# A change to a kernel

A Trainium2 kernel in Tile. Each change is traced through the code before it is run; then its result is given, and at the end why.

## The inputs

From the reference program:

~~~python
D_MODEL = 1024
BATCH = 1
SEQ = 512
DEPTH = 1
HEAD_DIM = 64
FOX_HEADS = 8
FOX_WIDTH = FOX_HEADS * HEAD_DIM
DIFF_HEADS = 4
DIFF_QK_WIDTH = DIFF_HEADS * 2 * HEAD_DIM
DIFF_V_DIM = 2 * HEAD_DIM
DIFF_V_WIDTH = DIFF_HEADS * DIFF_V_DIM
IN_WIDTH = 3 * FOX_WIDTH + FOX_HEADS + 2 * DIFF_QK_WIDTH + DIFF_V_WIDTH + 2 * D_MODEL
MEM_LEN = 256
CROSS_HEADS = 4
CROSS_WIDTH = CROSS_HEADS * HEAD_DIM
N_GROUPS = 4
EXPERTS_PER_GROUP = 8
N_EXPERTS = N_GROUPS * EXPERTS_PER_GROUP
TOP_K = 2
D_FF_EXPERT = 512
MOE_BLOCK = 256
Q_BLOCK = 128
ROPE_THETA = 10000.0
NORM_EPS = 1e-6
SUBLN_EPS = 1e-5
FGATE_BIAS_INIT = 3.0
kernel_name = 'hybrid_fox_diffattn_hmoe_block'
~~~

The reference program's inputs, by name, type and shape:

~~~text
x: float32 [1, 512, 1024]
mem: float32 [1, 256, 1024]
positions: int32 [1, 512]
g_mix: float32 [1, 1024]
w_in: float32 [1, 1024, 5128]
b_fgate: float32 [1, 8]
w_branch_a: float32 [1, 512, 1024]
w_branch_b: float32 [1, 512, 1024]
w_out: float32 [1, 1024, 1024]
lambda_q1: float32 [1, 64]
lambda_k1: float32 [1, 64]
lambda_q2: float32 [1, 64]
lambda_k2: float32 [1, 64]
g_diff_sub: float32 [1, 128]
g_cross: float32 [1, 1024]
g_mem: float32 [1, 1024]
w_cq: float32 [1, 1024, 256]
w_ckv: float32 [1, 1024, 512]
w_co: float32 [1, 256, 1024]
g_ffn: float32 [1, 1024]
w_group: float32 [1, 1024, 4]
b_group: float32 [1, 4]
w_expert: float32 [1, 1024, 32]
b_expert: float32 [1, 32]
w_exp_gate: float32 [1, 32, 1024, 512]
w_exp_up: float32 [1, 32, 1024, 512]
w_exp_down: float32 [1, 32, 512, 1024]
g_final: float32 [1024]
~~~

## The kernel

This version passes the check below. Parts that the changes do not touch are left out, as marked.

~~~python
import math
from contextlib import ExitStack
from fractions import Fraction
import concourse.bass as bass
import concourse.tile as tile
from concourse import mybir
from concourse.bass import ds
from concourse._compat import with_exitstack
F32 = mybir.dt.float32
F32R = mybir.dt.float32r
BF = mybir.dt.bfloat16
I32 = mybir.dt.int32
AF = mybir.ActivationFunctionType
OP = mybir.AluOpType
AX = mybir.AxisListType
P = 128
D = 1024
S = 512
NT = S // P
KD = D // P
MEM = 256
NE = 32
CAP = 64
QUAD = 4
NEG = -1.0e30
NPG = 18
NLD = 3
NPG2 = 4
RING = 15
EARLY = {10: "Z", 11: "Y"}
FF = 512
LAM0 = 0.8 - 0.6 * math.exp(-0.0)
@with_exitstack
def tile_hybrid_block(
    ctx: ExitStack,
    tc: tile.TileContext,
    x, mem, w_branch_a, w_branch_b, w_out, g_mem, w_cq, w_ckv, w_co, x_t, w_inp, small_a, small_b, small_c, w_gu, w_dn, out,
):
    nc = tc.nc
    V, A, PE, G = nc.vector, nc.scalar, nc.tensor, nc.gpsimd
    cp = ctx.enter_context(tc.tile_pool(name="cp", bufs=1))
    pgp = ctx.enter_context(tc.tile_pool(name="pgp", bufs=NPG))
    ps = ctx.enter_context(tc.tile_pool(name="ps", bufs=1, space=bass.MemoryType.PSUM))
    ctx.enter_context(tc.manual_schedule())
    wstack, cstack = ExitStack(), ExitStack()
    c2 = cstack.enter_context(tc.tile_pool(name="c2", bufs=1, side="right"))
    c1 = wstack.enter_context(tc.tile_pool(name="c1", bufs=1))
    wk = wstack.enter_context(tc.tile_pool(name="wk", bufs=2))
    def page(shape, dt, name):
        return pgp.tile(list(shape), dt, name=name, tag="pg")
    bufs = {"w": 7, "pt": 5, "xn": 3, "tiny": 32, "ld": NLD}
    def work(shape, dt, name, tag="w"):
        return wk.tile(list(shape), dt, name=name, tag=tag, bufs=bufs[tag])
    def half(shape, dt, name):
        return work(shape, dt, name, "pt")
    def big(name, shape=(P, D), dt=F32, tag="xn"):
        return work(shape, dt, name, tag)
    def tiny(shape, name, dt=F32):
        return work(shape, dt, name, "tiny")
    def bank(name, tag):
        return ps.tile([P, 512], F32, name=name, tag=tag, bufs={"a": 2, "s": 4, "y": 2}[tag])
    def bcast(ap, n):
        return bass.AP(tensor=ap.tensor, offset=ap.offset, ap=[[0, P], [1, n]])
    xv = x[0].rearrange("(t p) d -> p t d", p=P)
    X = [page([P, 2, D], F32, f"x{i}") for i in range(2)]
    def xt(t):
        return X[t // 2][:, t % 2]
    def gvec(src, name, tag="xn"):
        t = big(name, tag=tag)
        nc.sync.dma_start(t, bcast(src, D))
        return t
    sma = c1.tile([P, 409], F32, name="sma")
    nc.scalar.dma_start(sma, small_a)
    gm, gcc, bf, invf, gsub = (sma[:, a:b] for a, b in ((0, 8), (8, 16), (16, 24), (24, 56), (376, 377)))
    lamv = sma[:, 56:312].rearrange("p (i c) -> p i c", c=64)
    lg_r = sma[:, 312:376].rearrange("p (k c) -> p k c", c=8)
    pos_i = sma[:, 377:381].bitcast(I32)
    A.preload_act_table_set("natural_log_exp_and_others")
    XT = []
    def xt_load(t):
        XT.append(big(f"xT{t}", (P, KD, P)))
        nc.sync.dma_start(XT[t].rearrange("p k s -> p (k s)"), x_t[t])
    xt_load(0)
    class Stream:
        def __init__(self):
            self.spec, self.raw, self.hl = [], {}, {}
            self.loaded = self.done = self.next = 0
            self.lazy = False
            self.pool = set(range(12, 64)) - {57, 59}
            self.scale, self.new, self.land, self.ahead = {}, {}, {}, {}
        def add(self, src, k, n):
            self.spec.append((src, k, n))
            return len(self.spec) - 1
        def load(self, upto):
            while self.loaded < min(upto, 2 * len(self.spec), self.done + self.ahead.get(self.loaded // 2, NLD)):
                i, j = divmod(self.loaded, 2)
                src, k, n = self.spec[i]
                sl = slice(j * k // 2, (j + 1) * k // 2)
                if i in self.land:
                    if j == 0:
                        self.land[i] = page([P, k, n], F32, f"wr{i}")
                    raw = self.land[i][:, sl]
                else:
                    raw = work([P, k // 2, n], F32, f"wr{i}{j}", "ld")
                self.raw[self.loaded] = raw
                nc.sync.dma_start(raw, src[:, sl])
                if i in self.scale:
                    G.tensor_tensor(raw, raw, self.scale[i][:, sl, None].to_broadcast([P, k // 2, n]), op=OP.mult)
                self.loaded += 1
        def split(self, upto):
            while self.done < min(upto, 2 * len(self.spec)):
                i, j = divmod(self.done, 2)
                self.load(self.done + 1)
                _, k, n = self.spec[i]
                if j == 0:
                    self.hl[i] = [self.new.get((i, u), page)([P, k, n], F32R, f"w{u}{i}") for u in "hl"]
                hi, lo = self.hl[i]
                sl = slice(j * k // 2, (j + 1) * k // 2)
                split(hi[:, sl], lo[:, sl], self.raw[self.done], G if self.done in self.pool else V)
                self.done += 1
                self.load(self.done + 4)
        def use(self, i, j=0):
            self.split(2 * i + 1 + j)
            self.next = 2 * i + 3 + j
            if not self.lazy:
                self.more()
            return self.hl[i]
        def more(self):
            self.split(self.next)
    def split(hi, lo, src, E=V):
        A.activation(hi, src, AF.Copy)
        E.tensor_tensor(lo, src, hi.bitcast(F32), op=OP.subtract)
    W = Stream()
    def wcols(col):
        return W.add(w_inp[(col - 8 * (col > 1536)) // 256].rearrange("p (k n) -> p k n", k=KD), KD, 256)
    c_fv = [0, 0]
    c_fq, c_fk, c_dq, c_dk, c_dv = [0, 0], [0, 0], [0, 0], [0, 0], [0, 0]
    c_fv[0] = wcols(1024)
    c_fq[0] = wcols(0)
    c_fk[0] = wcols(512)
    c_fv[1] = wcols(1280)
    c_fq[1] = wcols(256)
    c_fk[1] = wcols(768)
    c_dq[0] = wcols(1544)
    c_dk[0] = wcols(2056)
    c_dv[0] = wcols(2568)
    c_dq[1] = wcols(1800)
    c_dk[1] = wcols(2312)
    c_dv[1] = wcols(2824)
    W.load(2)
    xt_load(1)
    nc.sync.dma_start(X[0], xv[:, 0:2])
    xt_load(2)
    W.load(3)
    jp = c1.tile([P, P], F32, name="jp")
    G.iota(jp, pattern=[[1, P]], base=0, channel_multiplier=-1, allow_small_or_imprecise_dtypes=True)
    identf = cp.tile([P, P], F32, name="identf")
    V.tensor_scalar(identf, jp, 0.0, None, op0=OP.is_equal)
    epsd = cp.tile([P, 1], F32, name="epsd")
    G.memset(epsd, 1e-6)
    onesf = c1.tile([P, P], F32, name="onesf")
    G.memset(onesf, 1.0)
    onesb = c2.tile([P, P], BF, name="onesb")
    G.memset(onesb, 1.0)
    smc = cp.tile([P, 2 * KD], F32, name="smc")
    gfc, gfn = smc[:, 0:KD], smc[:, KD:2 * KD]
    smb = c2.tile([P, KD * 36 + 36], F32, name="smb")
    wr = smb[:, 0:KD * 36].rearrange("p (k c) -> p k c", c=36)
    br = smb[:, KD * 36:]
    rT = c1.tile([P, NT], F32, name="rT")
    RT = c1.tile([P, S], F32, name="RT")
# ... lines 172 to 186 left out
    def newton(yf, v, name, y2=None):
        t = tiny([P, 1], f"{name}_t")
        V.scalar_tensor_tensor(t, yf, v, yf, op0=OP.mult, op1=OP.mult)
        V.tensor_scalar(t, t, -0.5, 1.5, op0=OP.mult, op1=OP.add)
        y2 = tiny([P, 1], f"{name}_z") if y2 is None else y2
        V.tensor_tensor(y2, yf, t, op=OP.mult)
        return y2
# ... lines 194 to 212 left out
    def t4(dst, src, n=4):
        for j in range(n):
            PE.transpose(dst[:, j * P:(j + 1) * P], src[:, j * P:(j + 1) * P], identf)
    def mm3(o, lh, ll, rh, rl, first, last):
        PE.matmul(o, lh, rh, start=first, stop=False)
        PE.matmul(o, lh, rl, start=False, stop=False)
        PE.matmul(o, ll, rh, start=False, stop=last)
    def gemm(o, nk, lh, ll, rh, rl):
        for k in range(nk):
            mm3(o, lh(k), ll(k), rh(k), rl(k), k == 0, k == nk - 1)
    HH = [page([P, 4, S], F32R, f"hh{q}") for q in range(2)]
    HL = [page([P, 4, S], F32R, f"hl{q}") for q in range(2)]
    def hk(H, k, sl=slice(0, S)):
        return H[k // 4][:, k % 4, sl]
    fv = page([P, NT, 512], F32, "fv")
    def nat_unit(chunk, t, dst, d0, name, nt=1, tag="a"):
        wh, wl = W.use(chunk, t // 2)
        o = bank(f"{name}p{t}", tag)
        for i in range(nt):
            sl = slice((t + i) * P, (t + i + 1) * P)
            gemm(o[:, 256 * i:256 * i + 256], KD, lambda k: hk(HH, k, sl), lambda k: hk(HL, k, sl),
                 lambda k: wh[:, k, :], lambda k: wl[:, k, :])
        def evac():
            for i in range(nt):
                A.activation(dst[:, t + i, d0:d0 + 256], o[:, 256 * i:256 * i + 256], AF.Copy, scale=rT[:, t + i:t + i + 1])
        return evac
    def t_unit(chunk, j, evac, name):
        wh, wl = W.use(chunk, j)
        o = bank(f"{name}p{j}", "a")
        sl = slice(j * P, (j + 1) * P)
        gemm(o, KD, lambda k: wh[:, k, sl], lambda k: wl[:, k, sl], lambda k: hk(HH, k), lambda k: hk(HL, k))
        return lambda: evac(j, o)
    def h_split(t, qs=(0, 1)):
        sl = slice(t * P, (t + 1) * P)
        for q in qs:
            split(HH[q][:, :, sl], HL[q][:, :, sl], XT[t][:, 4 * q:4 * q + 4])
    def h_gain(t, E, k0=0, n=KD):
        v = XT[t][:, k0:k0 + n]
        E.tensor_tensor(v, v, gm[:, k0:k0 + n, None].to_broadcast([P, n, P]), op=OP.mult)
    def h_stat(t):
        rms_stat(xt(t), f"nx{t}", out=rT[:, t:t + 1])
# ... lines 254 to 256 left out
    W.lazy = True
# ... lines 258 to 264 left out
    for t in range(NT):
        evs.append(nat_unit(c_fv[0], t, fv, 0, "fv0", tag="as"[t // 2]))
        if t + 1 < NT:
            h_split(t + 1)
# ... lines 269 to 283 left out
    W.lazy = False
    lg = c1.tile([P, KD, 16], F32R, name="lg")
# ... lines 286 to 299 left out
    def fox_unit(c, w, j):
        if c not in fqk:
            fqk[c] = [page([P, 2, 2, S], F32R, f"fqk{c}{u}") for u in "hl"]
        h, l = (t[:, w, j] for t in fqk[c])
        sc = 0.125 if w == 0 else 1.0
        def evac(j, o):
            v = work([P, S], F32, f"fn{w}{c}{j}")
            V.tensor_tensor(v, o, RT, op=OP.mult)
            A.activation(h, v, AF.Copy, scale=sc)
            V.scalar_tensor_tensor(l, v, sc, h.bitcast(F32), op0=OP.mult, op1=OP.subtract)
        return t_unit((c_fq, c_fk)[w][c], j, evac, f"f{'qk'[w]}{c}")
# ... lines 311 to 328 left out
    trif = c1.tile([P, P], F32, name="trif")
    V.tensor_scalar(trif, jp, 0.0, None, op0=OP.is_ge)
    identb = c1.tile([P, P], BF, name="identb")
    V.tensor_scalar(identb, jp, 0.0, None, op0=OP.is_equal)
    maskb = c1.tile([P, P], BF, name="maskb")
    V.tensor_scalar(maskb, jp, 0.0, NEG, op0=OP.is_gt, op1=OP.mult)
    ltb = c2.tile([P, P], BF, name="ltb")
    V.tensor_scalar(ltb, jp, 0.0, None, op0=OP.is_ge)
    cT = big("cT", (64, S), F32R)
    jm = c1.tile([64, 8], F32, name="jm")
    G.iota(jm, pattern=[[-1, 8]], base=0, channel_multiplier=1, allow_small_or_imprecise_dtypes=True)
    jm2 = c1.tile([64, 8], F32, name="jm2")
    V.tensor_scalar(jm2, jm, 0.0, -1.0, op0=OP.is_equal, op1=OP.mult)
    V.tensor_scalar(jm, jm, 32.0, -1.0, op0=OP.is_equal, op1=OP.mult)
    sel8 = c1.tile([64, 8], F32R, name="sel8")
# ... lines 344 to 351 left out
    cq = c1.tile([P, NT, 8], F32, name="cq")
# ... lines 353 to 361 left out
    def cut(v, nbits):
        m, e = math.frexp(v)
        s = 2.0 ** (nbits - e)
        return math.floor(v * s) / s
    rot = {}
    def scratch(i):
        return rot["sc"][:, i].rearrange("p (t f) -> p t f", f=32)
    def rotary_angles():
# ... lines 370 to 377 left out
        MAGIC = 1.5 * 2.0 ** 23
# ... lines 379 to 400 left out
        def horner(coefs, r):
            G.tensor_scalar(r, z2, coefs[-1], coefs[-2], op0=OP.mult, op1=OP.add)
            for c in reversed(coefs[:-2]):
                G.tensor_tensor(r, r, z2, op=OP.mult)
                G.tensor_scalar(r, r, c, None, op0=OP.add)
            return r
# ... lines 407 to 419 left out
    def rotary_spread():
        r = big("rot", (P, 2, S))
        for i, nm in enumerate("cs"):
            pt = bank("pt4" + nm, "s")
            t4(pt, rot["d4" + nm].rearrange("p t a b -> p (t a b)"))
            V.tensor_tensor(r[:, i], pt, RT, op=OP.mult)
        rot["cos"], rot["sin"] = r[:, 0], r[:, 1]
    lam = c1.tile([P, 1], F32, name="lam")
    gs8 = c1.tile([P, 1], F32, name="gs8")
    def lam_calc():
        V.tensor_scalar(gs8, gsub, 1.0 - LAM0, None, op0=OP.mult)
        es = []
        for i in range(2):
            lj = work([P, 64], F32, f"lj{i}")
            l = tiny([P, 1], f"l{i}")
            V.tensor_tensor_reduce(lj, lamv[:, 2 * i], lamv[:, 2 * i + 1], 1.0, 0.0, OP.mult, OP.add, l)
            e = tiny([P, 1], f"e{i}")
            A.activation(e, l, AF.Exp)
            es.append(e)
        V.scalar_tensor_tensor(lam, es[0], LAM0, es[1], op0=OP.add, op1=OP.subtract)
    YAH = page([P, 4, S], F32R, "yah")
    YAL = page([P, 4, S], F32R, "yal")
    def qk_mm(banks, rows, d, j, q0, n):
        for u, w in ((0, 0), (0, 1), (1, 0)):
            for o, r0 in zip(banks, rows):
                r = slice(r0, r0 + 64)
                PE.matmul(o[:, 0:n], d[u][r, 0, j, q0:q0 + P], d[w][r, 1, j, 0:n], start=(u + w == 0), stop=False)
    class Fox:
        state = {}
        def __init__(self, pr, b):
            self.pr, self.b, self.n = pr, b, (b + 1) * P
        def prep(self):
            st = Fox.state[self.pr] = {"cb": big(f"cb{self.pr}", (P, 2, S))}
            for i in range(2):
                o = bank(f"cbp{self.pr}{i}", "s")
                h = 2 * self.pr + i
                PE.matmul(o, sel8[:, h:h + 1].to_broadcast([64, P]), cT, start=True, stop=True)
                A.activation(st["cb"][:, i, :], o, AF.Copy)
        def scores(self):
            pr, b, n = self.pr, self.b, self.n
            d = fqk[pr // 2]
            self.banks = [bank(f"sf{pr}{b}{i}", "s") for i in range(2)]
            qk_mm(self.banks, [0, 64], d, pr % 2, b * P, n)
            for i in range(2):
                PE.matmul(self.banks[i][:, b * P:n], identb, maskb, start=False, stop=True)
# ... lines 465 to 481 left out
        def combine(self):
            ri = tiny([P, 2], f"ri{self.pr}{self.b}")
            V.reciprocal(ri, self.ls)
            for i in range(2):
                p = self.p[i][:, 0:self.n]
                V.tensor_scalar(p, p, ri[:, i:i + 1], None, op0=OP.mult)
        def trans(self):
            self.tb = [bank(f"tf{self.pr}{self.b}{i}", "s") for i in range(2)]
            for i in range(2):
                t4(self.tb[i], self.p[i], self.b + 1)
        def copy(self):
            self.pt = []
            for i in range(2):
                r = half([P, S], F32, f"pf{self.pr}{self.b}{i}")
                (V.tensor_copy if i == 0 else A.copy)(r[:, 0:self.n], self.tb[i][:, 0:self.n])
                self.pt.append(r)
        def av(self):
            pr, b = self.pr, self.b
# ... lines 500 to 512 left out
    swp = c1.tile([P, P], F32R, name="swp")
    def swap_matrix():
        for i in range(4):
            sl = slice(32 * i, 32 * i + 32)
            sg = 1.0 if i % 2 else -1.0
            V.tensor_scalar(swp[:, sl], jp[:, sl], 32.0 * sg, sg, op0=OP.is_equal, op1=OP.mult)
    def rope_unit(g, w, j):
# ... lines 520 to 523 left out
        def evac(j, o):
# ... lines 525 to 527 left out
            def rest():
                sw = bank(nm + "s", "a")
                PE.matmul(sw, swp, h, start=True, stop=False)
                PE.matmul(sw, swp, l, start=False, stop=True)
                b1 = work([P, S], F32, nm + "b")
                V.tensor_tensor(b1, sw, rot["sin"], op=OP.mult)
                V.tensor_tensor(a1, a1, b1, op=OP.add)
                split(h, l, a1)
            late.append(rest)
        return t_unit((c_dq, c_dk)[w][g], j, evac, f"d{'qk'[w]}{g}")
    YB = {}
    class Diff:
        state = {}
        def __init__(self, g, b):
            self.g, self.b, self.n = g, b, (b + 1) * P
        def scores(self):
            g, b, n = self.g, self.b, self.n
            d = dqk[g]
            self.banks = [bank(f"sd{g}{b}{i}", "s") for i in range(4)]
            for j in range(2):
                qk_mm(self.banks[2 * j:2 * j + 2], [0, 64], d, j, b * P, n)
            for i in range(4):
                PE.matmul(self.banks[i][:, b * P:n], identb, maskb, start=False, stop=True)
        def soft(self):
            g, b, n = self.g, self.b, self.n
            mx = tiny([P, 4], f"dx{g}{b}")
            bi = tiny([P, 4], f"db{g}{b}")
            ls = tiny([P, 4], f"dl{g}{b}")
            p = []
            for i in range(4):
                V.tensor_reduce(mx[:, i:i + 1], self.banks[i][:, 0:n], axis=AX.X, op=OP.max)
                V.tensor_scalar(bi[:, i:i + 1], mx[:, i:i + 1], -0.125, None, op0=OP.mult)
                t = work([P, S], F32, f"T{g}{b}{i}")
                A.activation(t[:, 0:n], self.banks[i][:, 0:n], AF.Exp, bias=bi[:, i:i + 1], scale=0.125,
                             accum_out=ls[:, i:i + 1])
                p.append(t)
            self.p, self.ls = p, ls
        def combine(self):
            g, b, n = self.g, self.b, self.n
            ri = tiny([P, 4], f"dr{g}{b}")
            V.reciprocal(ri, self.ls)
            rl = tiny([P, 4], f"dm{g}{b}")
            V.tensor_scalar(rl, ri, lam, None, op0=OP.mult)
            for u in range(2):
                p1, p2 = self.p[2 * u], self.p[2 * u + 1]
                V.tensor_scalar(p2[:, 0:n], p2[:, 0:n], rl[:, 2 * u + 1:2 * u + 2], None, op0=OP.mult)
                V.scalar_tensor_tensor(p1[:, 0:n], p1[:, 0:n], ri[:, 2 * u:2 * u + 1], p2[:, 0:n],
                                       op0=OP.mult, op1=OP.subtract)
        def trans(self):
            self.tb = [bank(f"td{self.g}{self.b}{i}", "s") for i in range(2)]
            for i in range(2):
                t4(self.tb[i], self.p[2 * i], self.b + 1)
        def copy(self):
            self.pt = []
            for i in range(2):
                r = half([P, S], F32, f"pd{self.g}{self.b}{i}")
                (V.tensor_copy if i == 0 else A.copy)(r[:, 0:self.n], self.tb[i][:, 0:self.n])
                self.pt.append(r)
        def av(self):
            g, b = self.g, self.b
            if b % 2 == 0:
                Diff.state["y"] = bank(f"zo{g}{b}", "y").rearrange("p (t h d) -> p t h d", t=2, h=2)
            yo = Diff.state["y"]
            for u in range(2):
                h = 2 * g + u
                for j in range(b + 1):
                    PE.matmul(yo[:, b % 2, u], self.pt[u][:, j * P:(j + 1) * P], dv[:, j, h * P:(h + 1) * P],
                              start=(b % 2 == 0 and u == 0 and j == 0), stop=(j == b), skip_group_check=True)
            if b % 2 == 1:
                s4 = tiny([P, 2, 2], f"s4{g}{b}")
                sj = work([P, 2, 2, P], F32, f"sj{g}{b}")
                for u in range(2):
                    for hh in range(2):
                        A.activation(sj[:, u, hh], yo[:, u, hh], AF.Square, accum_out=s4[:, u, hh:hh + 1])
                self.r4 = rsqrt(s4.rearrange("p a b -> p (a b)"), 4, 1.0 / P, 1e-5, f"rq{g}{b}")
                self.yo = yo
                return self.finish
        def scale(self):
            yn = work([P, 4, P], F32, f"zn{self.g}{self.b}")
            V.tensor_tensor(yn, self.yo.rearrange("p t h d -> p (t h) d"),
                            self.r4[:, :, None].to_broadcast([P, 4, P]), op=OP.mult)
            self.yn = yn
        def finish(self):
            g, b = self.g, self.b
            pt = bank(f"tz{g}{b}", "a")
            for u in range(2):
                for hh in range(2):
                    PE.transpose(pt[:, (2 * hh + u) * P:(2 * hh + u + 1) * P], self.yn[:, 2 * u + hh, :], identf)
            ptv = pt.rearrange("p (h q) -> p h q", h=2)
            def evac():
                yh = YB["h"][:, 2 * g:2 * g + 2, (b - 1) * P:(b + 1) * P]
                yl = YB["l"][:, 2 * g:2 * g + 2, (b - 1) * P:(b + 1) * P]
                A.activation(yh, ptv, AF.Copy, scale=gs8)
                V.scalar_tensor_tensor(yl, ptv, gs8, yh.bitcast(F32), op0=OP.mult, op1=OP.subtract)
            return evac
    ckv = w_ckv[0].rearrange("(k p) n -> p k n", p=P)
    M = {}
    def mem_load():
        M["x"] = page([P, 2, D], F32, "mt")
        nc.sync.dma_start(M["x"], mem[0].rearrange("(t p) d -> p t d", p=P))
        M["g"] = gvec(g_mem, "gb_mem")
    def mem_stat():
        ss = tiny([P, 2], "nm_ss")
        for t in range(2):
            junk = work([P, D], BF, f"nm{t}_j")
            A.activation(junk, M["x"][:, t], AF.Square, accum_out=ss[:, t:t + 1])
        M["r"] = rsqrt(ss, 2, 1.0 / D, 1e-6, "nm")
    def mem_norm(t):
        M["xn", t] = xn = big(f"nm{t}_n")
        V.scalar_tensor_tensor(xn, M["x"][:, t], M["r"][:, t:t + 1], M["g"], op0=OP.mult, op1=OP.mult)
    def mem_trans(t):
        if t == 0:
            M["h"] = page([P, KD, MEM], F32R, "mth")
            M["l"] = page([P, KD, MEM], F32R, "mtl")
        sl = slice(t * P, (t + 1) * P)
        for q in range(2):
            pt = bank(f"tm{t}{q}", "s")
            t4(pt, M["xn", t][:, q * 512:(q + 1) * 512])
            split(M["h"][:, 4 * q:4 * q + 4, sl], M["l"][:, 4 * q:4 * q + 4, sl],
                  pt.rearrange("p (a b) -> p a b", b=P))
        return None
    c_kv = {}
    def kv_unit(i, j):
        if "k" not in M:
            M["k"] = page([P, 4, MEM], F32R, "kch")
            M["v"] = c2.tile([P, 2, MEM], F32, name="cv")
        wh, wl = W.use(c_kv[i], j)
        o = bank(f"kv{i}{j}", "a")[:, 0:256]
        sl = slice(j * P, (j + 1) * P)
        if i == 0:
            gemm(o, KD, lambda k: wh[:, k, sl], lambda k: wl[:, k, sl], lambda k: M["h"][:, k, :],
                 lambda k: M["l"][:, k, :])
        else:
            gemm(o, KD, lambda k: M["h"][:, k, sl], lambda k: M["l"][:, k, sl], lambda k: wh[:, k, :],
                 lambda k: wl[:, k, :])
        if i == 0:
            return lambda: split(M["k"][:, j], M["k"][:, 2 + j], o)
        return lambda: A.activation(M["v"][:, j], o, AF.Copy)
    wbr = [w[0].rearrange("(k p) n -> p k n", p=P) for w in (w_branch_a, w_branch_b)]
    c_ga, c_wa, c_gb, c_wb = [], [], [], []
    for c in range(4):
        c_ga.append(wcols(3080 + 256 * c))
        if c % 2 == 1:
            c_wa.append(W.add(wbr[0][:, :, 256 * (c - 1):256 * (c + 1)], 4, 512))
    for c in range(4):
        c_gb.append(wcols(4104 + 256 * c))
        if c == 3:
            for i in range(2):
                c_kv[i] = W.add(ckv[:, :, 256 * i:256 * i + 256], KD, 256)
        if c % 2 == 1:
            c_wb.append(W.add(wbr[1][:, :, 256 * (c - 1):256 * (c + 1)], 4, 512))
    GT = {}
    def gate_unit(br_, c, j):
        key = (br_, c // 2)
        if key not in GT:
            GT[key] = page([P, 4, S], F32, f"g{br_}{c // 2}")
        d = GT[key][:, 2 * (c % 2) + j]
        def evac(j, o):
            V.tensor_tensor(d, o, RT, op=OP.mult)
            A.activation(d, d, AF.Tanh, scale=0.5)
        return t_unit((c_ga, c_gb)[br_][c], j, evac, f"w{br_}{c}")
    MH, ML = {}, {}
    def branch_unit(br_, c, j):
        wh, wl = W.use((c_wa, c_wb)[br_][c], j // 2)
        YH, YL = (YAH, YAL) if br_ == 0 else (YB["h"], YB["l"])
        o = bank(f"br{br_}{c}{j}", "a")
        sl = slice(j * P, (j + 1) * P)
        gemm(o, 4, lambda k: wh[:, k, sl], lambda k: wl[:, k, sl], lambda k: YH[:, k, :], lambda k: YL[:, k, :])
        def evac():
            ga = GT[br_, c][:, j]
            V.scalar_tensor_tensor(ga, ga, 1.0, o, op0=OP.add, op1=OP.mult)
            if br_ == 0:
                return
            if not MH:
                for i in range(2):
                    MH[i] = page([P, KD, S // 2], F32R, f"mh{i}")
                    ML[i] = page([P, KD, S // 2], F32R, f"ml{i}")
            V.tensor_tensor(ga, ga, GT[0, c][:, j], op=OP.add)
            for i in range(2):
                sl = slice(i * S // 2, (i + 1) * S // 2)
                A.activation(MH[i][:, 4 * c + j], ga[:, sl], AF.Copy, scale=0.5)
                V.scalar_tensor_tensor(ML[i][:, 4 * c + j], ga[:, sl], 0.5, MH[i][:, 4 * c + j].bitcast(F32),
                                       op0=OP.mult, op1=OP.subtract)
        return evac
    units = []
    dv = None
    def u_fv1():
        for t in range(0, NT, 2):
            units.append(lambda t=t: nat_unit(c_fv[1], t, fv, 256, "fv1", 2))
    def u_dv(c):
        for t in range(0, NT, 2):
            units.append(lambda t=t: nat_unit(c_dv[c], t, dv, 256 * c, f"dv{c}", 2))
    u_fv1()
    for w in range(2):
        for j in range(2):
            units.append(lambda w=w, j=j: fox_unit(1, w, j))
    for w in range(2):
        for j in range(2):
            units.append(lambda w=w, j=j: rope_unit(0, w, j))
    u_dv(0)
    for w in range(2):
        for j in range(2):
            units.append(lambda w=w, j=j: rope_unit(1, w, j))
    u_dv(1)
    for br_ in range(2):
        for c in range(4):
            for j in range(2):
                if (br_, c) == (1, 3):
                    units.append(lambda j=j: mem_trans(j))
                units.append(lambda br_=br_, c=c, j=j: gate_unit(br_, c, j))
            if (br_, c) == (0, 3):
                units.append(lambda: mem_load())
            if (br_, c) == (1, 0):
                units.append(lambda: mem_stat())
            if (br_, c) in ((1, 1), (1, 2)):
                units.append(lambda c=c: mem_norm(c - 1))
            if (br_, c) == (1, 3):
                for i in range(2):
                    for j in range(2):
                        units.append(lambda i=i, j=j: kv_unit(i, j))
            if c % 2 == 1:
                for j in range(4):
                    units.append(lambda br_=br_, c=c, j=j: branch_unit(br_, c // 2, j))
    wov = w_out[0].rearrange("(k p) n -> p k n", p=P)
    c_wo = [W.add(wov[:, :, 256 * c:256 * c + 256], KD, 256) for c in range(4)]
    c_cq = W.add(w_cq[0].rearrange("(k p) n -> p k n", p=P), KD, 256)
    W.scale[c_cq] = gcc
    c_co = W.add(w_co[0].rearrange("(k p) n -> p k n", p=P), 2, D)
    W.ahead = {c_wo[2]: 4, c_wo[3]: 3, c_cq: 2, c_co: 2}
    W.land = dict.fromkeys(W.ahead)
    units.reverse()
    its = [Fox(pr, b) for pr in range(4) for b in range(NT)] + [Diff(g, b) for g in range(2) for b in range(NT)]
    def unit():
        ev = None
        while ev is None:
            ev = units.pop()()
        return ev
    prev = fin = done = rows = None
    W.lazy = True
    Fox(0, 0).prep()
    for n, it in enumerate(its):
        it.scores()
        it.soft()
        while late:
            late.pop(0)()
        fe = rows() if rows is not None else None
        ev = unit()
        if fe is not None:
            fe()
        fin2 = prev.av() if prev is not None else None
        if n == 1:
            swap_matrix()
        if n == 2:
            rotary_angles()
        if n == 3:
            rotary_tables()
        if n == 4:
            lam_calc()
        if n == 5:
            rotary_spread()
        if n == 7:
            dv = page([P, NT, 512], F32, "dv")
        it.combine()
        if fin is not None and isinstance(done, Diff):
            done.scale()
        W.more()
        if isinstance(it, Diff):
            ev()
            while late:
                late.pop(0)()
            ev = unit()
            W.more()
        it.trans()
        if isinstance(it, Diff):
            it.copy()
            ev()
        else:
            ev()
            it.copy()
        rows = fin
        if isinstance(it, Fox) and it.b == NT - 1 and it.pr < 3:
            Fox(it.pr + 1, 0).prep()
        if n == 15:
            YB["h"] = page([P, 4, S], F32R, "ybh")
            YB["l"] = page([P, 4, S], F32R, "ybl")
        done, prev, fin = prev, it, fin2
    W.lazy = False
    fe = rows()
    ev = unit()
    fe()
    fin2 = prev.av()
    ev()
    ev = unit()
    ev()
    ev = unit()
    prev.scale()
    fe = fin2()
    ev()
    fe()
    while units:
        unit()()
        if len(units) == 4:
            X = [page([P, 2, D], F32, f"xr{i}") for i in range(2)]
            for i in range(2):
                nc.sync.dma_start(X[i], xv[:, 2 * i:2 * i + 2])
        if len(units) < 4:
            W.split(2 * c_wo[1] + 2 - len(units))
    A.preload_act_table_set("natural_log_exp_and_others")
    wstack.close()
    pg2 = ctx.enter_context(tc.tile_pool(name="pg2", reuse_waits="tile", bufs=NPG2))
    gq = ctx.enter_context(tc.tile_pool(name="gq", reuse_waits="tile", bufs=1))
    wk = wstack.enter_context(tc.tile_pool(name="wk2", reuse_waits="tile", bufs=2))
    bufs = {"w": 1, "tiny": 32, "q": 2, "qt": 1, "y": 1, "hT": 2, "R": NT}
    def page2(shape, dt, name):
        return pg2.tile(list(shape), dt, name=name, tag="pg2")
    W.new[c_co, "h"] = page2
    def out_unit(t, c, *more):
        wh, wl = W.hl[c_wo[c]]
        o = {}
        for u in (t, *more):
            o[u] = bank(f"wop{c}{u}", "a")[:, 0:256]
            for k in range(KD - 1 if more else KD):
                out_part(o[u], u, wh, wl, k)
        for u in (t, *more):
            if more:
                out_part(o[u], u, wh, wl, KD - 1)
            xs = xt(u)[:, 256 * c:256 * c + 256]
            V.tensor_tensor(xs, o[u], xs, op=OP.add)
    def out_part(o, t, wh, wl, k):
        sl = slice(t % 2 * P, (t % 2 + 1) * P)
        mm3(o, MH[t // 2][:, k, sl], ML[t // 2][:, k, sl], wh[:, k, :], wl[:, k, :], k == 0, k == KD - 1)
    CX = {}
    def x_stat(t, name, pool=False):
        CX[name, t] = rms_stat(xt(t), f"{name}{t}", pool)
    def cross_trans(t):
        CX["h", t] = c = page2([P, 2, KD, P], F32R, f"chl{t}")
        pts = [bank(f"tc{t}{q}", "s") for q in range(2)]
        for q in range(2):
            t4(pts[q], xt(t)[:, q * 512:(q + 1) * 512])
        for q in range(2):
            split(c[:, 0, 4 * q:4 * q + 4], c[:, 1, 4 * q:4 * q + 4], pts[q].rearrange("p (a b) -> p a b", b=P))
    def cross_q(t):
        c = CX["h", t]
        wh, wl = W.hl[c_cq]
        o = bank(f"cq{t}", "a")[:, 0:256]
        gemm(o, KD, lambda k: c[:, 0, k], lambda k: c[:, 1, k], lambda k: wh[:, k, :], lambda k: wl[:, k, :])
        CX["q", t] = q = work([P, 256], F32, f"cqn{t}", "q")
        A.activation(q, o, AF.Copy, scale=CX["nc", t])
    def cross_qt(t):
        pt = bank(f"cqt{t}", "s")
        t4(pt, CX["q", t], 2)
        CX["qt", t] = q = work([P, 2, 2, P], F32R, f"cqT{t}", "qt")
        split(q[:, 0], q[:, 1], pt[:, 0:256].rearrange("p (a b) -> p a b", b=P))
    def cross_scores(t):
        CX["s", t] = banks = [bank(f"cs{t}{i}", "s") for i in range(2)]
        q, k = CX["qt", t], M["k"]
        for m in range(2):
            for u, w in ((0, 0), (0, 1), (1, 0)):
                for i in range(2):
                    r = slice(64 * i, 64 * i + 64)
                    PE.matmul(banks[i][:, m * MEM:(m + 1) * MEM], q[r, u, m], k[r, 2 * w + m], start=(m + u + w == 0),
                              stop=(u == 1), skip_group_check=True)
    def cross_soft(t):
        mx = tiny([P, 4], f"cmx{t}")
        CX["l", t] = ls = tiny([P, 4], f"cls{t}")
        CX["pp", t] = pp = page2([P, 2, 2, S], F32, f"cp{t}")
        CX["p", t] = p = [pp[:, 0, i].rearrange("p (m k) -> p m k", m=2) for i in range(2)]
        for i in range(2):
            b = CX["s", t][i]
            V.tensor_reduce(mx[:, 2 * i:2 * i + 2], b.rearrange("p (m k) -> p m k", m=2), axis=AX.X, op=OP.max,
                            negate=True)
            for m in range(2):
                A.activation(p[i][:, m, :], b[:, m * MEM:(m + 1) * MEM], AF.Exp, bias=mx[:, 2 * i + m:2 * i + m + 1],
                             accum_out=ls[:, 2 * i + m:2 * i + m + 1])
    def cross_scale(t):
        ri = tiny([P, 4], f"cri{t}")
        V.reciprocal(ri, CX["l", t])
        for i in range(2):
            p = CX["p", t][i]
            for m in range(2):
                V.tensor_scalar(p[:, m], p[:, m], ri[:, 2 * i + m:2 * i + m + 1], None, op0=OP.mult)
    def cross_ptrans(t):
        CX["pt", t] = r = []
        for i in range(2):
            b = bank(f"cpt{t}{i}", "s")
            t4(b, CX["p", t][i].rearrange("p m k -> p (m k)"))
            w = CX["pp", t][:, 1, i]
            (V.tensor_copy if i == 0 else A.copy)(w, b)
            r.append(w)
    def cross_av(t):
        yo = bank(f"cy{t}", "y")
        for m in range(2):
            for j in range(2):
                for i in range(2):
                    h = 2 * m + i
                    PE.matmul(yo[64 * i:64 * i + 64, m * P:m * P + P], M["v"][:, j, h * 64:h * 64 + 64],
                              CX["pt", t][i][:, (2 * m + j) * P:(2 * m + j + 1) * P], start=(m + j == 0), stop=(j == 1),
                              skip_group_check=True)
        CX["yT", t] = y = work([P, 2, 2, P], F32R, f"cyT{t}", "y")
        split(y[:, 0], y[:, 1], yo[:, 0:256].rearrange("p (a b) -> p a b", b=P))
    def cross_out(t):
        wh, wl = W.hl[c_co]
        y = CX["yT", t]
        for c in range(2):
            o = bank(f"co{t}{c}", "a")
            sl = slice(512 * c, 512 * c + 512)
            gemm(o, 2, lambda k: y[:, 0, k], lambda k: y[:, 1, k], lambda k: wh[:, k, sl], lambda k: wl[:, k, sl])
            xs = xt(t)[:, sl]
            V.tensor_tensor(xs, o, xs, op=OP.add)
    L = cp.tile([P, NT, 36], F32, name="L")
    def ffn_split(t):
        if t % 2 == 0:
            for u in "hl":
                CX[u, t // 2] = page([P, 2, D], F32R, f"hn{u}{t // 2}")
        h, l = CX["h", t // 2][:, t % 2], CX["l", t // 2][:, t % 2]
        r = CX["nf", t]
        A.activation(h, xt(t), AF.Copy, scale=r)
        V.scalar_tensor_tensor(l, xt(t), r, h.bitcast(F32), op0=OP.mult, op1=OP.subtract)
    def ffn_stat(t):
        x_stat(t, "nf", True)
    def x_trans(t):
        CX["hT", t] = hT = work([P, KD, P], F32, f"hT{t}", "hT")
        for q in range(2):
            pt = bank(f"tr{t}{q}", "s")
            t4(pt, xt(t)[:, q * 512:(q + 1) * 512])
            (V.tensor_copy if q == 0 else A.copy)(hT[:, 4 * q:4 * q + 4].rearrange("p a b -> p (a b)"), pt)
    def router(t):
        hT = CX["hT", t]
        o = bank(f"lg{t}", "y")
        for k in range(KD):
            PE.matmul(o[0:36, 0:P], wr[:, k], hT[:, k], start=(k == 0), stop=(k == KD - 1))
        lT = work([36, P], F32, f"lT{t}", "q")
        V.tensor_copy(lT, o[0:36, 0:P])
        CX["lT", t] = lT
    def router_t(t):
        o = bank(f"lgt{t}", "y")
        PE.transpose(o[:, 0:36], CX["lT", t], identf[0:36, 0:36])
        V.scalar_tensor_tensor(L[:, t], o[:, 0:36], CX["nf", t], br, op0=OP.mult, op1=OP.add)
    def iota(shape, pattern, base, mult, name, pool=cp):
        t = pool.tile(shape, F32, name=name)
        G.iota(t, pattern=pattern, base=base, channel_multiplier=mult, allow_small_or_imprecise_dtypes=True)
        return t
# ... lines 970 to 973 left out
    ge64 = c2.tile([P, 1], F32, name="ge64")
    G.tensor_scalar(ge64, slot_p, 64.5, -64.0, op0=OP.is_gt, op1=OP.mult)
    G.tensor_tensor(slot_p, slot_p, ge64, op=OP.add)
    identr = cp.tile([NE, NE], BF, name="identr")
    G.tensor_copy(identr, identf[0:NE, 0:NE])
    Mb = c2.tile([P, NT, NE], BF, name="Mb")
    Wh = [cp.tile([P, NT, NE], F32, name=f"Wh{i}") for i in range(2)]
    mm_ = cp.tile([P, NT, 3], F32, name="mm_")
    def route(t):
        R = work([P, 4, NE + 4], F32, f"R{t}", "R")
# ... lines 984 to 987 left out
        def g8(v):
            return v.rearrange("p (g e) -> p g e", g=4)
        def masked(out, v, pen, m):
            return lambda: V.tensor_tensor_reduce(g8(out), g8(v), pen, 1.0, -3.4e38, OP.add, OP.max, m)
        def ranked(out, v, m, down):
            return lambda: V.scalar_tensor_tensor(out, v, m, down, op0=OP.is_equal, op1=OP.mult)
        def top(k, v):
            return lambda: V.tensor_reduce(k, v, axis=AX.X, op=OP.max)
        def compare(out, v, k, op, by=None):
            return lambda: V.tensor_scalar(out, v, k, by, op0=op, **({} if by is None else {"op1": OP.mult}))
# ... lines 998 to 1014 left out
    def route_step(t):
        if t not in routes:
            routes[t] = route(t)
        routes[t].pop(0)()
    rk = cp.tile([P, NT, NE], F32, name="rk")
    GQ, XG = {}, {}
    def ranks(t):
        if t == 0:
            CX["pr"] = bank("pr", "y")
        for u in range(t + 1):
            PE.matmul(CX["pr"][:, t * NE:(t + 1) * NE], ltb if u == t else onesb, Mb[:, u], start=(t == 0),
                      stop=(u == t), skip_group_check=True)
        V.tensor_tensor(rk[:, t], CX["pr"][:, t * NE:(t + 1) * NE], Mb[:, t], op=OP.mult)
    def onehot(q, t):
        if t == 0:
            GQ[q] = gq.tile([P, NT, QUAD, CAP], F32R, name="G", tag="G")
        V.tensor_tensor(GQ[q][:, t], rk[:, t, QUAD * q:QUAD * q + QUAD, None].to_broadcast([P, QUAD, CAP]),
                        slot_f[:, None, :].to_broadcast([P, QUAD, CAP]), op=OP.is_equal)
    def gather(q, kb, t, o, first):
        for u in "hl":
            PE.matmul(o, CX[u, t // 2][:, t % 2, kb * P:(kb + 1) * P], GQ[q][:, t].rearrange("p e s -> p (e s)"),
                      start=(first and u == "h"), stop=(t == NT - 1 and u == "l"), skip_group_check=True)
    def gather0(t, i):
        if t == 0 and i == 0:
            CX["g0"] = [bank(f"ga{i}", "s") for i in range(4)]
        o = CX["g0"][i].rearrange("p (j s) -> p j s", j=2)
        for j in range(2):
            gather(0, 2 * i + j, t, o[:, j], t + j == 0)
    class Experts:
        def __init__(self):
            self.pages, self.pool, self.next = {}, {}, 0
            self.early = {}
        def fetch(self, new, e, i):
            if i < 4:
                t, w = new([P, 2, 2, FF], F32, f"gu{i}"), w_gu
            else:
                t, w, i = new([P, 2, 2, FF], F32, f"dn{i}"), w_dn, i - 4
            src = w[e, i] if isinstance(e, int) else w[ds(e, 1), i].rearrange("o p n -> (o p) n")
            nc.sync.dma_start(t.rearrange("p a b f -> p (a b f)"), src)
            return t
        def load(self, new):
            while self.next in EARLY:
                self.next += 1
            if self.next < 6 * NE:
                self.pool[self.next] = new
                self.one(self.next, new)
                self.next += 1
# ... lines 1062 to 1077 left out
        def used(self, *ns):
            for n in ns:
                if n != max(EARLY):
                    self.load(self.pool[n])
    EX = Experts()
# ... lines 1083 to 1120 left out
    whl = cp.tile([P, NT, NE, 2], F32R, name="whl")
    cnti = cp.tile([1, NE + 1], I32, name="cnti")
    wstack.close()
    cstack.close()
    mk = ctx.enter_context(tc.tile_pool(name="mk", reuse_waits="tile", bufs=2))
    def mt(shape, name, dt=F32, bufs=2):
        return mk.tile(list(shape), dt, name=name, tag=name, bufs=bufs)
# ... lines 1128 to 1150 left out
    WS = {}
    mA = mt([P, 5, 256], "A", F32, 1)
    def gather_out(q, kb, o):
        if kb == 0:
            XG[q] = XG[q - 1] if q else page([P, KD, QUAD * CAP], F32, "xg")
        A.activation(XG[q][:, kb], o, AF.Copy, scale=gfc[:, kb:kb + 1])
    def gather_all(q, kb):
        o = bank(f"ga{kb}", "s")[:, 0:QUAD * CAP]
        for t in range(NT):
            gather(q, kb, t, o, t == 0)
        gather_out(q, kb, o)
    def slot_weights(q):
        o = bank("ws", "s")
        for i in range(2):
            for t in range(NT):
                PE.matmul(o[:, 4 * i:4 * i + 4], GQ[q][:, t, 2 * i:2 * i + 2].rearrange("p e s -> p (e s)"),
                          whl[:, t, QUAD * q + 2 * i:QUAD * q + 2 * i + 2].rearrange("p e u -> p (e u)"),
                          start=(i + t == 0), stop=(t == NT - 1), skip_group_check=True)
        w = mt([P, 2], "ws")
        for a in range(2):
            r = slice(CAP * a, CAP * a + CAP)
            V.tensor_reduce(w[r], o[r, 0:8].rearrange("p (i a u) -> p i a u", a=2, u=2)[:, :, a], axis=AX.X, op=OP.add)
        WS[2 * q], WS[2 * q + 1] = w[:, 0:1], w[:, 1:2]
    def gate_up(gu, xg, w, i):
        for j in range(2):
            for f in range(2):
                PE.matmul(gu[64 * f:64 * f + 64, :], xg(2 * i + j), w[:, :, j, 256 * f:256 * f + 256],
                          start=(i + j == 0), stop=(i + j == 4))
    def silu_mul(gu, th, h):
        A.activation(th, gu[:, 0:256], AF.Tanh, scale=0.5)
        V.scalar_tensor_tensor(th, th, 1.0, gu[:, 0:256], op0=OP.add, op1=OP.mult)
        V.tensor_tensor(h, th, gu[:, 256:512], op=OP.mult)
        return h
    def hidden_t(h, hT):
        pt = bank("pth", "s")
        t4(pt, h, 2)
        A.activation(hT.rearrange("p a b s -> p (a b s)"), pt[:, 0:256], AF.Copy, scale=0.5)
        return hT
    def slot4(t):
        return t.rearrange("p (a b s) -> p a b s", a=2, b=2)
    def down(hT, w, f, y, js=(0, 1)):
        for j in js:
            for a in range(len(hT)):
                PE.matmul(y[j][64 * a:64 * a + 64, :], hT[a][:, f % 2, f // 2], w(a, f)[:, j, f % 2],
                          start=(f == 0), stop=(f == 3))
    def down_out(y, ws, rows, y2=None, js=(0, 1)):
        y2 = y2 or mt([P, 2, 2, FF], "Y", F32R, 1)
        yh, yl = y2[:, 0], y2[:, 1]
        for j in js:
            A.activation(yh[rows, j], y[j][rows], AF.Copy, scale=ws)
            V.scalar_tensor_tensor(yl[rows, j], y[j][rows], ws, yh[rows, j].bitcast(F32), op0=OP.mult, op1=OP.subtract)
        return yh[rows], yl[rows]
    at = xt
    def combine(y, oh, t):
        banks = [bank(f"cb{j}", "s") for j in range(2)]
        for u in range(2):
            for j in range(2):
                PE.matmul(banks[j], oh[:, t * P:(t + 1) * P], y[u][:, j], start=(u == 0), stop=(u == 1))
        for j in range(2):
            sl = slice(512 * j, 512 * j + 512)
            xs = at(t)[:, sl]
            V.tensor_tensor(xs, banks[j], xs, op=OP.add)
    rkT = mA[0:NE, 3].bitcast(BF)
    def slots_t(p):
        o = bank("oh", "s")
        for a in range(2):
            PE.matmul(o[64 * a:64 * a + 64, :], identr[:, 2 * p + a:2 * p + a + 1].to_broadcast([NE, CAP]), rkT,
                      start=True, stop=True)
        oh = mt([P, S], "ohT", F32R, 1)
        V.tensor_scalar(oh, o, slot_p, None, op0=OP.is_equal)
        return oh
    def ranks_t():
        prt = bank("prt", "y")
        for t in range(NT):
            PE.transpose(prt[0:NE, t * P:(t + 1) * P], rk[:, t], identf)
        A.activation(rkT, prt[0:NE, :], AF.Copy)
# ... lines 1227 to 1275 left out
    def x_bank(t):
        xb[t] = b = bank(f"xb{t}", "assy"[t])
        PE.matmul(b, identf, at(t)[:, 512:], start=True, stop=False)
    def first_rows(i):
        if i == 0:
            gather0(NT - 1, 0)
        if i == 1:
            ranks_t()
        if i < 3:
            gather0(NT - 1, i + 1)
        for i in [0, 1] if i == 0 else [i + 1] if i < 3 else []:
            for j in range(2):
                gather_out(0, 2 * i + j, CX["g0"][i][:, 256 * j:256 * j + 256])
    gfin = []
    def gain_rows():
        dg = page([P, KD, P], F32, "dg")
        ones = mA[:, 4, 0:P]
        G.memset(ones, 1.0)
        V.tensor_tensor(dg, identf[:, None, :].to_broadcast([P, KD, P]), gfn[:, :, None].to_broadcast([P, KD, P]),
                        op=OP.mult)
        gfin.append(gq.tile([P, D], F32, name="gfin", tag="G"))
        for j in range(2):
            o = bank(f"gf{j}", "s")
            PE.matmul(o, ones, dg[:, 4 * j:4 * j + 4].rearrange("p a b -> p (a b)"), start=True, stop=True)
            A.activation(gfin[0][:, 512 * j:512 * j + 512], o, AF.Copy)
    prev = None
    for p in range(NE // 2):
# ... lines 1303 to 1306 left out
        for a in range(2):
# ... lines 1308 to 1317 left out
            if e == 0:
                weights()
            h.append(silu_mul(gu, mA[:, 4 * a], mA[:, 4 * a]))
            if a == 0 and more and qi == 0 and p > 0:
                for t in range(NT):
# ... lines 1323 to 1333 left out
        for t in range(NT):
# ... lines 1335 to 1341 left out
            if t == 1:
                hT.append(hidden_t(h[1], slot4(mA[:, 2])))
        if late:
            slot_weights(q + 1)
# ... lines 1346 to 1359 left out
    def down_half(j, fs=range(4)):
        for f in fs:
            down(hT, lambda a, f: EX.pages[2 * p + a, 4 + f // 2], f, y, (j,))
    def rows(o, t, j, first):
        for u in range(2):
            PE.matmul(o, oh[:, t * P:(t + 1) * P], y2[:, u, j], start=first and u == 0, stop=(u == 1))
    def half_sum(t):
        b = bank(f"cl{t}", "sass"[t])
        rows(b, t, 0, True)
        xs = at(t)[:, 0:512]
        V.tensor_tensor(xs, b, xs, op=OP.add)
    def half_stat(t):
        xs = at(t)[:, 0:512]
        if t < NT // 2:
            A.activation(junk, xs, AF.Square, accum_out=st[:, t, 0:1])
        else:
            V.tensor_tensor_reduce(junk2, xs, xs, 1.0, 0.0, OP.mult, OP.add, st[:, t, 0:1])
        G.tensor_scalar(st[:, t, 2:3], st[:, t, 0:1], 1.0 / D, 1e-6, op0=OP.mult, op1=OP.add)
    def half_gain(t):
        xs = at(t)[:, 0:512]
        G.tensor_tensor(xs, xs, gfin[0][:, 0:512], op=OP.mult)
    def last(t):
        if t == NT - 1:
            x_bank(t)
        rows(xb[t], t, 1, False)
        s1, q, ln, r0 = (st[:, t, i:i + 1] for i in range(1, 5))
        A.activation(junk, xb[t], AF.Square, accum_out=s1)
        A.activation(ln, s1, AF.Ln, scale=1.0 / D, bias=q)
        A.activation(r0, ln, AF.Exp, scale=-0.5)
    def factor(t):
        s1, q, _, r0, v, w, r = (st[:, t, i:i + 1] for i in range(1, 8))
        E = V if t in (0, NT - 1) else G
        E.tensor_scalar(v, s1, 1.0 / D, q, op0=OP.mult, op1=OP.add)
        E.tensor_tensor(w, r0, v, op=OP.mult)
        E.tensor_tensor(w, w, r0, op=OP.mult)
        E.tensor_scalar(w, w, -0.5, 1.5, op0=OP.mult, op1=OP.add)
        E.tensor_tensor(r, r0, w, op=OP.mult)
    def norm(t):
        r = st[:, t, 7:8]
        xo = page([P, D], F32, "xo")
        if t == 0:
            V.tensor_scalar(xo[:, 0:512], at(t)[:, 0:512], r, None, op0=OP.mult)
        else:
            A.activation(xo[:, 0:512], at(t)[:, 0:512], AF.Copy, scale=r)
        V.scalar_tensor_tensor(xo[:, 512:], xb[t], r, gfin[0][:, 512:], op0=OP.mult, op1=OP.mult)
        for sl in (slice(0, 512), slice(512, D)) if t in (0, NT - 1) else (slice(0, D),):
            nc.sync.dma_start(ov[:, t, sl], xo[:, sl])
# ... lines 1407 to 1433 left out
_INV_FREQ = (
# ... lines 1435 to 1443 left out
_INS = ['x', 'mem', 'w_branch_a', 'w_branch_b', 'w_out', 'g_mem', 'w_cq', 'w_ckv', 'w_co', 'x_t', 'w_inp', 'small_a', 'small_b', 'small_c',
        'w_gu', 'w_dn']
_OUTS = [((1, 512, 1024), 'float32')]
def kernel(**inputs):
# ... lines 1448 to 1459 left out
    def cols(v):
        return v.reshape(-1, P).T
    def rows(v):
        return _np.broadcast_to(v.reshape(1, -1), (P, v.size))
    def tiles(v):
        return v.reshape(KD, P, -1).transpose(1, 0, 2).reshape(P, -1)
# ... lines 1466 to 1478 left out
    for name in _INS:
        a = _np.ascontiguousarray(given[name])
        arrays[f"in_{name}_dram"] = a
        args.append(nc.dram_tensor(f"in_{name}_dram", a.shape, _mybir.dt.from_np(a.dtype), kind="ExternalInput").ap())
    for i, (shape, dtype) in enumerate(_OUTS):
        dt = _mybir.dt.from_np(_np.dtype(dtype))
        args.append(nc.dram_tensor(f"out_{i}_dram", shape, dt, kind="ExternalOutput").ap())
# ... lines 1486 to 1491 left out
~~~

## The check

Each version is built for the chip and then run in the instruction-level simulator with its race detector on. The run must end, and the outputs must be finite and agree with the reference within bounds. A version can fail by a data race, a semaphore race, a deadlock, NaN or inf, wrong values, a read of memory that it has not written, or a refusal by the build. The simulator fills memory that was never written with NaN and refuses most reads of bytes that still belong to an earlier tile. Tile gives a tile its slot at its first write; tiles of one tag take their slots in the order in which the code first writes them, while other ready work may be reordered; a deadlock over slots is found when the kernel is built.

## Change 1, to the kernel above

~~~diff
--- before.py
+++ after.py
@@ -23,7 +23,7 @@
 CAP = 64
 QUAD = 4
 NEG = -1.0e30
-NPG = 18
+NPG = 19
 NLD = 3
 NPG2 = 4
 RING = 15
@@ -667,8 +667,8 @@
     c_ga, c_wa, c_gb, c_wb = [], [], [], []
     for c in range(4):
         c_ga.append(wcols(3080 + 256 * c))
-        if c % 2 == 1:
-            c_wa.append(W.add(wbr[0][:, :, 256 * (c - 1):256 * (c + 1)], 4, 512))
+    for c in range(2):
+        c_wa.append(W.add(wbr[0][:, :, 512 * c:512 * c + 512], 4, 512))
     for c in range(4):
         c_gb.append(wcols(4104 + 256 * c))
         if c == 3:
@@ -745,9 +745,9 @@
                 for i in range(2):
                     for j in range(2):
                         units.append(lambda i=i, j=j: kv_unit(i, j))
-            if c % 2 == 1:
+            for c2_ in ((), (0, 1))[c == 3] if br_ == 0 else ((), (c // 2,))[c % 2]:
                 for j in range(4):
-                    units.append(lambda br_=br_, c=c, j=j: branch_unit(br_, c // 2, j))
+                    units.append(lambda br_=br_, c=c2_, j=j: branch_unit(br_, c, j))
     wov = w_out[0].rearrange("(k p) n -> p k n", p=P)
     c_wo = [W.add(wov[:, :, 256 * c:256 * c + 256], KD, 256) for c in range(4)]
     c_cq = W.add(w_cq[0].rearrange("(k p) n -> p k n", p=P), KD, 256)
@@ -791,7 +791,7 @@
         if fin is not None and isinstance(done, Diff):
             done.scale()
         W.more()
-        if isinstance(it, Diff):
+        for _ in range(isinstance(it, Diff) + (it.b == NT - 1)):
             ev()
             while late:
                 late.pop(0)()
~~~

### Trace

1. Hunks in order.
 - `NPG = 19`: tag "pg" gets one more 8 KiB slot.
 - Stream: all four `c_ga` chunks are registered before both `c_wa` chunks.
 - Units: both branch-0 products move behind gate (0,3); branch 1 keeps c=1 and c=3.
 - Main loop: `for _ in range(isinstance(it, Diff) + (it.b == NT - 1))` replaces `if`, so more units are popped per item (tag "a" banks, weight pages, GT pages).

2. Space. Pages grow from 147456 to 155648 bytes. `wk`: 14336+10240+12288+1024+12288 = 50176. Printed `c1` about 7104, `c2` about 4160, `cp` about 4032. The old printed sum is 212928, and `slot_f` and `slot_p` (creation left out) add about 288, giving 213216. That already exceeds 208 KiB (212992), so the passing build's reserve must be smaller than 16 KiB; its setting is in left-out lines. The new sum is 221408, under 224 KiB (229376). The printed lines show no refusal.

3. Does stream order match use order? Chunks 0-11 are unchanged, then ga 12-15, wa 16-17, gb 18-19, wb 20, gb 21-22, kv 23-24, wb 25. The conditional parses as `(...) if br_ == 0 else (...)`. Branch 0 at c=3 yields 0, 1; branch 1 yields 0 at c=1 and 1 at c=3. Units: gates (0,0..3), `mem_load`, branch a0, branch a1, gates (1,0). The orders agree. A `use(i, 1)` sets `next = 2i+4`, and the `W.more()` that follows every popped unit splits both halves of chunk i+1 before it is needed.

4. Numbering the units that return an evac: fv1 0-1, fox 2-5, rope0 6-9, dv0 10-11, rope1 12-15, dv1 16-17, gates 0 18-25, branch 0 26-33, gates (1,0) 34-35, gates (1,1) 36-37, branch (1,0,j) 38-41. The `mem_*` ones return None, and `unit()` goes past them.

5. Early trips. n=0,1,2 pop 0,1,2; n=3 pops 3 and 4; n=4 pops 5; n=5 pops rope unit 6. Is `rot` set before its evac? `rotary_spread()` at n=5 precedes `ev()`, and `rest` runs later still. n=7 pops 8 and 9; unit 10, the first to need `dv`, comes at n=8, after `dv = page(...)` at n=7. The left-out part of `rope_unit` is not guessed at.

6. Middle trips. n=11 pops 13, 14; n=15 pops 18, 19; n=16 20, 21; n=17 22, 23; n=18 24, 25. At n=19 branch (0,0,0) reads YAH. Fox(3,3) runs `av` at n=16; its returned `fin` becomes `rows` at the end of n=17 and runs at n=18. YAH is therefore filled before n=19.

7. Pages at n=20, when YB is first written: HH/HL 4, dqk1 2, dv 1, YA 2, GT 2, mt 1, YB 2, weights 4 = 18 of 19. After branch (0,1,3) YA is free and GT[1,0] takes a slot. No slot cycle appears there.

8. Last trips. n=19 pops 26-28, n=20 29-30, n=21 31-32, n=22 33-34, n=23 35-37. Total: 16 Fox + 4 extra + 16 Diff + 2 extra = 38, units 0 to 37. The old loop took 16+16 = 32, leaving branch (0,1,2), (0,1,3) and a gate for the three post-loop pops.

9. What do those three pops take now? After the loop: `fe = rows()`, `ev = unit()`, `fe()`, `fin2 = prev.av()`, then two more pops, `prev.scale()`, `fe = fin2()`, `ev()`, `fe()`. The first pop is unit 38, `branch_unit(1, 0, 0)`; the next two are j=1 and j=2. Each issues `gemm(o, 4, ..., lambda k: YH[:, k, :], lambda k: YL[:, k, :])` with `YB["h"]`, `YB["l"]`, over all four k and all 512 columns.

10. Who has written YB by then? `Diff.finish` writes `[:, 2*g:2*g+2, (b-1)*P:(b+1)*P]` for odd b. Diff(0,1), (0,3) and (1,1) have been finished through `rows` at n=20, 22 and the post-loop `rows()` at latest: Diff(1,1) is item 21, `av` at n=22, finish in the post-loop `rows()`, whose `fe()` follows unit 38. So unit 38 reads both k=2,3 halves unwritten: columns 0:256 are filled just afterwards, columns 256:512 only by the final `fe()` of Diff(1,3). All three popped branch units precede that final write. Tile adds no semaphore here that orders a read after a writer not yet emitted; it sees only a later write after a read.

11. The page slots of YB held earlier tiles, so those unwritten columns contain bytes of another tile, or NaN where never touched. Nothing earlier in steps 2-8 fails. The gather of unwritten YB columns is certain on every schedule, since it is fixed by code order. Forecast: the first failure is the branch-1 matmul's read of YB bytes never written under that tile. NaN or wrong sums would be only its later consequence.

Verdict before the run: it reads memory that it has not written, or goes out of bounds (chance of passing: 4 in 100).

### Result

The version read memory that it had not written, or went out of bounds.

~~~text
RuntimeError: Attempt to read data for sbuf tensor ybh_2219 (id: 323) accessed memory that's potentially conflicting with
  - wl15_2425 (line 50, id: 351)
~~~

## Trying a fix

Step 10 already found it: `ybh` (id 323) is the `YB["h"]` that unit 38 reads too early, and `wl15` (id 351), chunk 15's low half, last owned the unwritten bytes. The denser main loop sets this off; branch 1 must wait for the final `fe()`.

~~~diff
--- before.py
+++ after.py
@@ -814,14 +814,8 @@
     W.lazy = False
     fe = rows()
-    ev = unit()
     fe()
     fin2 = prev.av()
-    ev()
-    ev = unit()
-    ev()
-    ev = unit()
     prev.scale()
     fe = fin2()
-    ev()
     fe()
     while units:
~~~

Units 38 to 40 now come from `while units`, after both remaining evacuations have filled `YB`. Their order and the stream's order stay, and the test `len(units) == 4` is still met. `dv` is last read before chunk 21 is split, so page demand does not grow. Branch 0 starts at n=19 with YAH complete. The remaining risk is a race or wrong value that the stopped run hid; it looks small. Chance of passing: 88 in 100.

The patched version passed the check.

The run bears out the cause: once the three early pops were gone, the check passed, though not on a chip. It is a cure: the branch-1 products now follow the writes they read. Given up is the overlap of three units with the last `Diff` stages; the denser loop stays. That YAH is complete at n=19 rests partly on the left-out end of the Fox `av`.

## Why change 1 failed

The rule is the stated check: most reads of bytes still belonging to an earlier tile are refused. Code order alone had protected these lines: in the first kernel the pops after the loop met two branch-0 products and a gate, none of which reads `YB`. A chip would be harmed too, by the code's own order: the products are issued before their input exists (not run).

The trace in hindsight. The forecast was right. Steps 8 to 10 decided it, and they hold: the recount gives 24 items, 8 extra pops for Diff and 6 for `it.b == NT - 1`. Step 1 says that both branch-0 products move behind gate (0,3); the second already stood there, and only the first moves. Step 2 rested on a guess for the left-out `slot_f` and `slot_p`; the run got past allocation, which settles its space doubt. Step 6 relied on the left-out end of the Fox `av`, and step 7 on the left-out `rope_unit` lines for the dqk pages; no slot deadlock was reported, and the patched version passed. Step 11 left another tile's bytes or NaN open; the message shows another tile's. The trace named no second fault, and the patched version showed none.

To carry over. When a change alters how many queued units a software-pipelined loop pops, recount which units land at the fixed pops after the loop, and check that every slice they read was written by an evacuation issued earlier.
